# A change to a kernel

A Trainium2 kernel in raw Bass. Each change is traced through the code before it is run; then its result is given, and at the end why.

## The inputs

From the reference program:

~~~python
D_MODEL = 1024
BATCH = 1
SEQ = 256
DEPTH = 2
GRID_W = 64
CTX_LEN = 256
N_MIXERS = 2
Q_BLOCK = 128
NORM_EPS = 1e-6
ROPE_THETA = 10000.0
N_MOD = 6
MLA_HEADS = 8
MLA_Q_RANK = 384
MLA_KV_RANK = 256
MLA_NOPE_DIM = 128
MLA_ROPE_DIM = 64
MLA_V_DIM = 128
GQA_HEADS = 8
GQA_KV_HEADS = 2
GQA_GROUP = GQA_HEADS // GQA_KV_HEADS
GQA_HEAD_DIM = 128
PEER_HEADS = 8
PEER_N_KEYS = 128
PEER_N_EXPERTS = PEER_N_KEYS * PEER_N_KEYS
PEER_KEY_DIM = 256
PEER_HALF_DIM = PEER_KEY_DIM // 2
PEER_TOPK = 16
PEER_CHUNK = 128
kernel_name = 'hybrid_mla_gqa_peer_dit'
_drawn_inputs = setup_inputs
def setup_inputs(seed: int = 0) -> dict:
    key = jax.random.key(seed)
    ks = jax.random.split(key, 64)
    counter = [0]
    def nrm(shape, scale):
        k = ks[counter[0]]
        counter[0] += 1
        return jax.random.normal(k, shape, jnp.float32) * scale
    def gain(n):
        return 1.0 + nrm((n,), 0.02)
    d = D_MODEL
    inp = {
        'x': nrm((BATCH, SEQ, d), 1.0),
        'c': nrm((BATCH, d), 1.0),
        'ctx': nrm((BATCH, CTX_LEN, d), 1.0),
        'c_ctx': nrm((d,), 1.0),
    }
    for i in range(DEPTH):
        pre = 'l%d_' % i
        inp[pre + 'ada_w'] = nrm((d, N_MOD * d), 0.5 * d ** -0.5)
        inp[pre + 'ada_b'] = nrm((N_MOD * d,), 0.01)
        inp[pre + 'norm_mix'] = gain(d)
        inp[pre + 'norm_ffn'] = gain(d)
        if i % N_MIXERS == 0:
            inp[pre + 'mla_w_in'] = nrm((d, MLA_Q_RANK + MLA_KV_RANK + MLA_ROPE_DIM), d ** -0.5)
            inp[pre + 'mla_q_norm'] = gain(MLA_Q_RANK)
            inp[pre + 'mla_w_uq'] = nrm((MLA_Q_RANK, MLA_HEADS * (MLA_NOPE_DIM + MLA_ROPE_DIM)), MLA_Q_RANK ** -0.5)
            inp[pre + 'mla_kv_norm'] = gain(MLA_KV_RANK)
            inp[pre + 'mla_w_ukv'] = nrm((MLA_KV_RANK, MLA_HEADS * (MLA_NOPE_DIM + MLA_V_DIM)), MLA_KV_RANK ** -0.5)
            inp[pre + 'mla_w_o'] = nrm((MLA_HEADS * MLA_V_DIM, d), (MLA_HEADS * MLA_V_DIM) ** -0.5)
        else:
            inp[pre + 'gqa_w_qkv'] = nrm((d, (GQA_HEADS + 2 * GQA_KV_HEADS) * GQA_HEAD_DIM), d ** -0.5)
            inp[pre + 'gqa_q_norm'] = gain(GQA_HEAD_DIM)
            inp[pre + 'gqa_k_norm'] = gain(GQA_HEAD_DIM)
            inp[pre + 'gqa_w_o'] = nrm((GQA_HEADS * GQA_HEAD_DIM, d), (GQA_HEADS * GQA_HEAD_DIM) ** -0.5)
        inp[pre + 'peer_w_query'] = nrm((d, PEER_HEADS * PEER_KEY_DIM), d ** -0.5)
        inp[pre + 'peer_k1'] = nrm((PEER_HEADS, PEER_N_KEYS, PEER_HALF_DIM), PEER_HALF_DIM ** -0.5)
        inp[pre + 'peer_k2'] = nrm((PEER_HEADS, PEER_N_KEYS, PEER_HALF_DIM), PEER_HALF_DIM ** -0.5)
        inp[pre + 'peer_u'] = nrm((PEER_N_EXPERTS, d), d ** -0.5)
        inp[pre + 'peer_v'] = nrm((PEER_N_EXPERTS, d), 1.0)
    inp['norm_out'] = gain(d)
    return inp
def setup_inputs(seed=0):
    import zlib
    import numpy as np
    out = dict(_drawn_inputs(seed))
    spreads = {}
    factors = {'l0_norm_mix': 4.983,
     'l0_mla_q_norm': 7.521,
     'l0_mla_kv_norm': 4.278,
     'l1_ada_b': 2.704,
     'l1_norm_mix': 8.0,
     'l1_gqa_q_norm': 8.0,
     'l1_gqa_k_norm': 8.0,
     'norm_out': 7.697,
     'l1_norm_ffn': 6.757}
    for name, (base, spread) in spreads.items():
        noise = np.random.default_rng([zlib.crc32(name.encode()), seed]).standard_normal(out[name].shape)
        drawn = base * np.exp(spread * noise) if base else spread * noise
        out[name] = __import__('jax').numpy.asarray(drawn.astype(out[name].dtype))
    for name, factor in factors.items():
        out[name] = (out[name] * factor).astype(out[name].dtype)
    return out
~~~

## The kernel

This version passes the check below. Parts that the changes do not touch are left out, as marked.

~~~python
import math
from contextlib import ExitStack
import numpy as np
import concourse.bass as bass
from concourse import mybir
F32, BF16, U32, I32 = mybir.dt.float32, mybir.dt.bfloat16, mybir.dt.uint32, mybir.dt.int32
ALU = mybir.AluOpType
ACT = mybir.ActivationFunctionType
AX = mybir.AxisListType
P = 128
D = 1024
KD = D // P
CTX, SEQ = 256, 256
TOK = CTX + SEQ
NC = TOK // P
CC = CTX // P
EPS = 1e-6
H = 8
NOPE, ROPE = 128, 64
QR, KVR = 384, 256
# ... lines 21 to 65 left out
class Kernel:
# ... lines 67 to 69 left out
    def sem(self, name):
        self.names += 1
        handle = self.nc.alloc_semaphore(name=f"{name}_{self.names}")
        self.phase_sems.append(handle)
        return handle
# ... lines 75 to 84 left out
    def build(self):
        nc = self.nc
        with ExitStack() as ctx:
            self.ctx = ctx
            sb = lambda n, s, d=F32: ctx.enter_context(nc.sbuf_tensor(n, s, d))
# ... lines 90 to 92 left out
            turned = sb("hT", [P, KD * TOK])
# ... lines 94 to 105 left out
    def ada_load_rows(self, layer, i, rows, eng, loaded):
        bias = self.ada_columns(self.dram["ada_b"][layer:layer + 1, :], i)
        for s in range(NQ):
            eng.dma_start(rows[s * Q:s * Q + 2], bias[s].broadcast_to([2, 512])).then_inc(loaded, 16)
# ... lines 110 to 123 left out
    def places(self):
        v = self.view
        A, X, S = self.arena, self.aux, self.small
# ... lines 127 to 148 left out
        self.cs, self.cs_late = v(X, 3584, KD, Q), v(X, 4992, KD, Q)
        self.gcol = v(S, 0, 5)
        self.ident2 = S[:, 8:72]
        self.iota = S[:, 72:88]
        self.iota_i = v(S, 88, TOPK, dtype=I32)
        self.idx = v(S, 104, 4, TOPK, dtype=I32)
# ... lines 155 to 162 stand in the diff
        self.posi = v(S, 440, 2, TOPK, dtype=U32)
        self.sel = v(S, 472, 2, TOPK)
# ... lines 165 to 171 stand in the diff
        self.gkT, self.gV = v(A, 24576, GKV, TOK), v(A, 25600, NC, GKV * P)
        self.w_kv = v(A, 27648, KD, 512)
        self.probs_g, self.pT_g = v(A, 27648, 2, TOK), v(A, 28672, 2, TOK)
        self.qT_g = v(A, 29696, 2, H, P)
        self.w_q_half = [v(A, 2 * D * at, KD, 512) for at in (10, 7)]
        self.w_o_half = [v(A, 2 * D * at, H // 2, D) for at in (2, 4)]
        self.M1, self.M0 = S[:, 312:344], S[:, 576:640]
# ... lines 179 to 182 left out
        self.tables = v(hc, D, 4, 2 * P)
        self.o_g, self.o_late = v(hc, 0, 2, P), v(hc, 0, H, P)
# ... lines 185 to 191 stand in the diff
    def mod_line(self, layer, kd, seg):
        at = layer * MODW + seg * D
        return self.modd[kd:kd + 1, at:at + D]
# ... lines 195 to 221 left out
    def trunk(self):
        nc, d, v, sem = self.nc, self.dram, self.view, self.sem
        self.places()
        self.ring_places()
        x, h, hT_at, bank, ident = self.x, self.h, self.hT_at, self.bank, self.ident
# ... lines 227 to 232 left out
        rope_rows_ctx = v(self.aux, 3328, CC, 2 * ROPE)
# ... lines 234 to 236 left out
        probs_ctx, pT_ctx = v(self.aux, 3840, CC, CTX), v(self.aux, 4352, CC, CTX)
# ... lines 238 to 240 left out
        kn_lat = self.qk[:, 1024:1536]
        h_lat = h[:, CC * D:]
# ... lines 243 to 250 stand in the diff
        steps = LAYERS * ADA_ROUNDS * KD
        self.modd = nc.dram_tensor("mod_rows", (2, LAYERS * MODW), F32, kind="Internal").ap()
# ... lines 253 to 268 left out
        ident_loaded, x_ctx_loaded, c_loaded, silu_done, cs_zero, ada_used, gains_loaded, bank_taken, rows_done, stored = (
            sem(n) for n in ("ident_loaded", "x_ctx_loaded", "c_loaded", "silu_done", "cs_zero", "ada_used", "gains_loaded", "bank_taken", "rows_done", "stored"))
        ada_loaded = [sem(f"ada_loaded{i}") for i in range(8)]
        rows_loaded = [sem(f"bias_loaded{i}") for i in range(2)]
        ctx_rows_loaded = sem("ctx_rows_loaded")
        rstd0_done, m_done, m0_copied, x_lat_loaded, nt_moved = (sem(n) for n in ("rstd0_done", "m_done", "m0_copied", "x_lat_loaded", "nt_moved"))
        w_in_loaded = [sem(f"w_in_loaded{i}") for i in range(2)]
        small_loaded, w_uv_loaded, rope_lat_loaded = (sem(n) for n in ("small_loaded", "w_uv_loaded", "rope_lat_loaded"))
# ... lines 277 to 290 stand in the diff
        iota_done, token, idx_ready, top_ready, gate_done = (sem(n) for n in ("iota_done", "token", "idx_ready", "top_ready", "gate_done"))
        gathered = [sem(f"gathered{i}") for i in range(16)]
        slots_free, dots_done, gelu_done, gate_ready, gid_done, diag_ready, acc_free = (
            sem(n) for n in ("slots_free", "dots_done", "gelu_done", "gate_ready", "gid_done", "diag_ready", "acc_free"))
        chain, warmed, part_used, acc_copied, closed = sem("chain"), sem("warmed"), sem("part_used"), sem("acc_copied"), sem("closed")
        kv_loaded, gqa_loaded, rows1_loaded = (
# ... lines 297 to 306 stand in the diff
            return (2 + hd % 4) if lat else hd % 4
        def head_turn(hd, lat):
# ... lines 309 to 328 left out
        def a_count(c, half):
            return CC * half + c + 1 if c < CC else 2 * c + half + 1
# ... lines 331 to 354 left out
        def raw_of(i):
            what = RAW[i]
            keys = not isinstance(what, str)
            chunk = what if keys else 2 if what[0] == "q" else 3
            return keys, chunk, GKV if keys else 4
# ... lines 360 to 363 left out
        with nc.Block() as block:
            @block.sync
            def _(sp):
# ... lines 367 to 385 left out
                sp.dma_start(x[:, 0:CC], d["tokens"][:, 0:CC]).then_inc(x_ctx_loaded, 16)
# ... lines 387 to 438 left out
                sp.dma_start(self.rope_rows, d["rope_rows"][:, CC:]).then_inc(rope_lat_loaded, 16)
                for j in range(2, 7):
                    job(j)
                sp.wait_ge(v_done, 8)
# ... lines 443 to 466 left out
                for kd in range(2):
                    sp.dma_start(self.mod_rows1[16 * kd:16 * kd + 16, :], self.modd[kd, MODW:MODW + 2 * D].rearrange("(r n) -> r n", n=P)).then_inc(gqa_loaded, 16)
                sp.dma_start(self.gain_g, d["gain_g"].broadcast_to([P, 2 * P]).rearrange("p (a b) -> p a b", a=2)).then_inc(gqa_loaded, 16)
                sp.dma_start(self.rope_g, d["rope_g"][:, CC:]).then_inc(gqa_loaded, 16)
# ... lines 471 to 481 left out
                sp.wait_ge(z_ready, 2)
                for i, seg in enumerate((G_A, SC_F)):
                    sp.dma_start(self.ffn_rows1[i], self.mod_row(1, LAT, seg)).then_inc(rows1_loaded, 16)
                sp.wait_ge(raw_done, 2)
# ... lines 486 to 494 left out
                sp.wait_ge(raw_done, 7)
# ... lines 496 to 498 left out
                sp.wait_ge(ptr_done, 8)
# ... lines 500 to 503 left out
                sp.wait_ge(added, NC + CC)
# ... lines 505 to 508 left out
                for ready, (i, at, width) in enumerate(((0, 0, D), (1, 0, D // 2), (1, D // 2, D // 2))):
                    sp.wait_ge(out_ready, ready + 1)
                    sp.dma_start(self.out[0, i * P:(i + 1) * P, at:at + width], h[:, (CC + i) * D + at:(CC + i) * D + at + width]).then_inc(out_stored, 16)
                sp.wait_ge(out_stored, 48)
# ... lines 513 to 519 stand in the diff
                def store_rows(r):
                    pool.wait_ge(rows_done, r + 1)
# ... lines 522 to 544 left out
                for n in range(SLOTS):
# ... lines 546 to 562 left out
                    if pos == 11 and prior is not None and n >= 64 and prior < 64:
                        pool.wait_ge(hf_ready, NC)
                    elif prior is not None and n >= FIRST * TOPK and prior < FIRST * TOPK and pos in (10, 11, 7, 8):
                        pool.wait_ge(raw_done, 9)
# ... lines 567 to 572 left out
                    elif pos == IN_ROWS:
                        pool.wait_ge(nt_done, 2 * NC)
                    elif pos == 11:
                        pool.wait_ge(hf_ready, CC)
                    elif pos >= 12:
                        pool.wait_ge(hf_ready, NC + CC)
                    elif pos < 4:
                        pool.wait_ge(y_done, 3 + pos)
# ... lines 581 to 584 left out
                    elif pos < 10:
                        pool.wait_ge(a_done, 2 * NC)
                    else:
                        pool.wait_ge(hf_ready, NC)
# ... lines 589 to 593 left out
            def _(pe):
                def ada(n):
# ... lines 596 to 598 left out
                    self.ada_products(bank[0], n % KD, ada_slot(n), self.cs if n < 40 else self.cs_late).then_inc(ada_used, 1)
# ... lines 600 to 631 left out
                def k_proj(hd, lat, b):
                    wk_head = head_views(hd, lat)[1]
                    width = TOK if lat else CTX
# ... lines 635 to 1136 left out
                pe.wait_ge(hf_ready, 2)
                transposes(1, h, (bank[6], bank[7]), ft_done)
                pe.wait_ge(ft_copied, 4)
# ... lines 1140 to 1182 left out
                        fill.run(2 * (n * NG + g) + 1)
            @block.scalar
# ... lines 1185 to 1191 stand in the diff
                def row_copies(c, banks, done, copied, count):
                    for q in range(2):
                        act.wait_ge(done, count + q + 1)
                        nc.scalar.copy(hT_at(slice(4 * q, 4 * q + 4), c * P, P), banks[q][:].rearrange("p (a b) -> p a b", a=4)).then_inc(copied, 1)
                def an_squares(c, banks, junk):
                    act.wait_ge(a_done, a_count(c, 0))
                    if c:
                        act.wait_ge(asq_done, 2 * c)
                    nc.scalar.activation(junk[:, 0:QR], banks[0][:, 0:QR], ACT.Square, accum_out=assq[:, c, 0:1]).then_inc(asq_done, 1)
# ... lines 1201 to 1208 stand in the diff
                    nc.scalar.mul(an[:, QR:QR + KVR], banks[1][:, 0:KVR], arstd[:, c, 1:2]).then_inc(an_scaled, 1)
                def first_rows(kd, stage):
                    cs = slice(CC * kd, CC * kd + CC)
                    if stage == 0:
                        act.wait_ge((x_ctx_loaded, x_lat_loaded)[kd], 16)
# ... lines 1214 to 1221 stand in the diff
                            nc.scalar.mul(h[:, c * D:(c + 1) * D], x[:, c, :], rstd[:, c:c + 1]).then_inc(h_ready, 1)
                def first_copies(c, banks, ks):
                    for k in ks:
                        act.wait_ge(nt_done, 2 * c + k // 4 + 1)
                        nc.scalar.activation(hT_at(k, c * P, P), banks[k // 4][:, k % 4 * P:k % 4 * P + P], ACT.Identity,
                                             bias=first_column(c, 0, k), scale=first_column(c, 1, k)).then_inc(nt_copied, 1)
# ... lines 1228 to 1237 left out
                for c in range(CC):
                    act.wait_ge(v_done, 2 * c + 1)
                    nc.scalar.copy(V[:, c, 0:512], (bank[7], bank[3])[c][:]).then_inc(v_copied, 1)
                    act.wait_ge(v_done, 2 * c + 2)
                    nc.scalar.copy(V[:, c, 512:], (bank[2], bank[4])[c][:]).then_inc(v_copied, 1)
# ... lines 1243 to 1250 left out
                def ctx_exps(u):
# ... lines 1252 to 1254 left out
                    for c in range(CC):
                        nc.scalar.activation(probs_ctx[:, c, :], bank[3][:, c * 256:c * 256 + 256], ACT.Exp,
                                             bias=nbias[:, 2 * u + c:2 * u + c + 1], scale=scale, accum_out=rsum[:, 2 * u + c:2 * u + c + 1]).then_inc(exp_done, 1)
                def ctx_copy_pt(u):
# ... lines 1259 to 1261 left out
                    nc.scalar.copy(pT_ctx, bank[5][:].rearrange("p (a b) -> p a b", a=CC)).then_inc(pt_copied, 1)
# ... lines 1263 to 1270 left out
                nc.scalar.copy(self.cs_late, self.cs).then_inc(silu_done, 1)
                first_rows(1, 0)
                def ffn_norm(c, i=None):
# ... lines 1274 to 1281 stand in the diff
                        act.wait_ge(sc_done, 20)
                    elif c:
# ... lines 1284 to 1305 left out
                def warm_gelu():
# ... lines 1307 to 1309 left out
                    nc.scalar.activation(self.warm, self.iota[:, 0:1], ACT.Gelu).then_inc(warmed, 1)
                def warm_sqrt():
# ... lines 1312 to 1314 left out
                    nc.scalar.activation(self.warm, self.iota[:, 0:1], ACT.Sqrt).then_inc(warmed, 1)
                def warm_exp():
                    act.wait_ge(warmed, warms[0])
                    warms[0] += 1
                    nc.scalar.activation(self.warm, self.iota[:, 0:1], ACT.Exp).then_inc(warmed, 1)
                def gates(m, warm=True):
                    act.wait_ge(top_ready, m + 1)
                    nc.scalar.activation(self.gate[:, m % 4, :], self.top, ACT.Exp, bias=self.nb, accum_out=self.es).then_inc(gate_done, 1)
# ... lines 1323 to 1366 left out
                def lat():
# ... lines 1368 to 1499 left out
                    yield 330
# ... lines 1501 to 1508 stand in the diff
                def z_copies(c, ks):
                    for k in ks:
                        act.wait_ge(zt_done, 2 * c + k // 4 + 1)
                        nc.scalar.activation(hT_at(k, MIX_TO[c], P), bank[6 + k // 4][:, k % 4 * P:k % 4 * P + P], ACT.Identity,
                                             bias=layer_column(c, 0, k), scale=layer_column(c, 1, k)).then_inc(zt_copied, 1)
                def raw_squares(i):
                    keys, c, heads = raw_of(i)
                    act.wait_ge(raw_done, RAW_COUNT[i])
                    if i:
                        act.wait_ge(turned, i)
                    for j in range(heads):
                        last = nc.scalar.activation(raw_temps(i)[1][:, j, :], raw_heads(i)[:, j, :], ACT.Square, accum_out=self.psq[:, i, j:j + 1])
                    last.then_inc(psq_done, 1)
                    if keys and i < 4:
                        nc.scalar.copy(self.gV[:, c, :], bank[RAW_BANK[i]][:, GKV * P:2 * GKV * P]).then_inc(gv_copied, 1)
                def last_values():
                    act.wait_ge(raw_done, 6)
# ... lines 1526 to 1533 stand in the diff
                    src = bank[TURN_BANK[i]][:, 0:heads * P].rearrange("p (a b) -> p a b", b=P)
                    dst = self.gkT[:, :, c * P:(c + 1) * P] if keys else self.qT_g[:, c - CC, 4 * int(RAW[i][1]):4 * int(RAW[i][1]) + 4, :]
                    nc.scalar.copy(dst, src).then_inc(ptr_copied, 1)
                def g_exps(u):
# ... lines 1538 to 1541 left out
                    nc.scalar.activation(self.probs_g[:, u % 2, :], b[:], ACT.Exp, bias=nbias[:, u:u + 1], scale=GQK,
# ... lines 1543 to 1564 left out
                        if u in between:
                            between[u]()
# ... lines 1567 to 1574 stand in the diff
                    act.wait_ge(evac_done, NC)
                    squares(3, zsq_done)
# ... lines 1577 to 1612 left out
                def copy_accumulators(c):
                    if c == 1:
                        act.wait_ge(hf_ready, NC)
# ... lines 1616 to 1669 left out
            def _(dve):
# ... lines 1671 to 1675 left out
                def ada_rows(r):
# ... lines 1677 to 1689 left out
                    first = ((SC_A, None, SC_F)[i] * D - i * ADA) // 512 * Q
                    part = at[first:first + 2 * Q]
                    gain = gains[(2 * Q if i == 0 else 0):(4 * Q if i == 0 else 2 * Q)]
                    nc.vector.scalar_tensor_tensor(out=part, in0=part, scalar=1.0, in1=gain, op0=ALU.add, op1=ALU.mult).then_inc(rows_done, 1)
                def norm_rows(c, scale_row, shift_row, ready):
# ... lines 1695 to 1704 stand in the diff
                    link(nc.vector.tensor_tensor(kr[:, 0, :], b[:, KVR:KVR + ROPE], rope[:, 0:ROPE], ALU.mult))
                    link(nc.vector.tensor_tensor(kr[:, 1, :], b[:, KVR + ROPE:KVR + 2 * ROPE], rope[:, ROPE:2 * ROPE], ALU.mult))
# ... lines 1707 to 1731 stand in the diff
                ada_rows(0)
                dve.wait_ge(m_done, 1)
# ... lines 1734 to 1736 left out
                for c, b in ((0, bank[6]), (1, bank[4])):
                    for k in range(4, KD):
                        dve.wait_ge(nt_done, 2 * c + 2)
                        nc.vector.tensor_scalar(hT_at(k, c * P, P), b[:, k % 4 * P:k % 4 * P + P],
# ... lines 1741 to 1747 stand in the diff
                for c in range(CC):
                    for j in range(6):
                        dve.wait_ge(at_done, 2 * c + j // 3 + 1)
                        src, dst = bank[5 + j // 3][:, (j % 3) * P:(j % 3 + 1) * P], cT[:, j, c * P:(c + 1) * P]
                        if j < 5:
                            nc.vector.tensor_scalar(dst, src, self.gcol[:, j:j + 1], None, ALU.mult).then_inc(at_copied, 1)
                        else:
                            nc.vector.tensor_copy(dst, src).then_inc(at_copied, 1)
                def rotate(dst, b, hd):
                    dve.wait_ge(qn_copied, hd + 1)
                    nc.vector.tensor_tensor(dst, b[:, 256:512], self.rope_cols, ALU.mult).then_inc(qr_copied, 1)
                def ctx_maxima(u):
# ... lines 1760 to 1762 left out
                    nc.vector.tensor_scalar(nbias[:, at], nmax[:, at], scale, None, ALU.mult).then_inc(mx_done, 1)
                def normalise(hd, probs, width):
# ... lines 1765 to 1767 left out
                    nc.vector.tensor_tensor(probs, probs, rinv[:, i:i + 2].unsqueeze(2).broadcast_to([P, 2, width]), ALU.mult).then_inc(p_ready, 1)
# ... lines 1769 to 1787 left out
                def add_half(c, n, b, gate_row, done, value):
                    dve.wait_ge(done, value)
                    xs = x[:, c, 512 * n:512 * n + 512]
                    link(nc.vector.tensor_tensor(b[:], b[:], gate_row[:, 512 * n:512 * n + 512], ALU.mult))
                    link(nc.vector.tensor_tensor(xs, xs, b[:], ALU.add))
                def add_mix(c, banks, gate_row, done, waits):
                    for n in range(2):
                        add_half(c, n, banks[n], gate_row, done, waits[n])
# ... lines 1796 to 1803 stand in the diff
                    link(nc.vector.max(out_v[:, 0:8], src))
                    link(nc.vector.max_index(out_i[:, 0:8], out_v[:, 0:8], src))
# ... lines 1806 to 1866 left out
                def dots(n, g, ks):
                    for o in ks:
# ... lines 1869 to 1872 left out
                        last = nc.vector.tensor_tensor_reduce(
                            out=slot_at(at)[:, 0:D], in0=slot_at(at)[:, 0:D], in1=h[:, c * D:(c + 1) * D], scale=1.0, scalar=0.0,
                            op0=ALU.mult, op1=ALU.add, accum_out=self.a[:, n % 2, k:k + 1])
                        if o == GRP - 1 or o == GRP - 2 and closes(n, g):
                            last.then_inc(dots_done, 1)
                dve.wait_ge(ctx_rows_loaded, 48)
# ... lines 1879 to 1885 stand in the diff
                dve.sem_inc(tops_done, 1)
                dve.wait_ge(stored, 16 * NQ * (LAYERS * ADA_ROUNDS - 1))
# ... lines 1888 to 1892 left out
                add_mix(1, (bank[6], bank[7]), self.mix_rows[:, 0], y_done, (6, 6))
                ffn_rstd(1)
                norm_rows(1, self.mix_rows[:, 1], self.gate_f, hf_ready)
                def add_output(e, stage, other):
                    c = ORDER[e]
                    for m in range(2):
# ... lines 1899 to 1901 left out
                        link(nc.vector.tensor_tensor(part[0:64], bank[m][64:P, :], even[0:64], ALU.add))
                        link(nc.vector.tensor_tensor(part[64:P], bank[2 + m][0:64, :], even[64:P], ALU.add))
                    dve.sem_inc(acc_free, 1)
                    if e % 2 == 0:
                        dve.wait_ge(rows_spread, (1, 5, 7)[e // 2])
# ... lines 1907 to 1915 stand in the diff
                def z_copies(c, ks):
                    for k in ks:
# ... lines 1918 to 1927 stand in the diff
                    link(nc.vector.reciprocal(self.prstd[:, i, 0:heads], self.pstd[:, i, 0:heads]))
                    if keys and i < 4:
                        dve.wait_ge(gv_copied, c + 1)
                    link(nc.vector.tensor_tensor(raw_temps(i)[0], raw_heads(i), self.prstd[:, i, 0:heads].unsqueeze(2).broadcast_to([P, heads, P]), ALU.mult))
                def raw_turn(i):
                    keys, c, heads = raw_of(i)
                    n1, n2, n3 = raw_temps(i)
                    if i:
                        dve.wait_ge(ptr_done, i)
                    if c < CC:
                        nc.vector.tensor_tensor(n3, n1, self.gain_g[:, 1, :].unsqueeze(1).broadcast_to([P, heads, P]), ALU.mult).then_inc(turned, 1)
# ... lines 1939 to 1945 left out
                    nc.vector.tensor_tensor(n3, n3, n2, ALU.add).then_inc(turned, 1)
# ... lines 1947 to 1954 left out
                def g_maxima(u):
# ... lines 1956 to 1958 left out
                    nc.vector.tensor_scalar(nbias[:, u:u + 1], nmax[:, u:u + 1], GQK, None, ALU.mult).then_inc(mx_done, 1)
                def g_normalise(u):
                    dve.wait_ge(exp_done, 4 * H + u + 1)
                    link(nc.vector.reciprocal(rinv[:, u:u + 1], rsum[:, u:u + 1]))
                    nc.vector.tensor_scalar(self.probs_g[:, u % 2, :], self.probs_g[:, u % 2, :], rinv[:, u:u + 1], None, ALU.mult).then_inc(p_ready, 1)
                def g_attention(first, between, behind={}):
                    for u in range(H):
# ... lines 1966 to 1968 left out
                        g_normalise(first + u)
# ... lines 1970 to 1980 stand in the diff
                        dve.wait_ge(rows_spread, 6)
                    for at, width in ((0, D),) if i == NC else ((0, D // 2), (D // 2, D // 2)):
                        nc.vector.scalar_tensor_tensor(out=h[:, c * D + at:c * D + at + width], in0=x[:, c, at:at + width], scalar=rstd[:, c:c + 1],
# ... lines 1984 to 1997 stand in the diff
                    ffn_rstd(2, NC)
                    norm_rows(2, self.ffn_rows1[1], self.ffn_rows1[2], hf_ready)
# ... lines 2000 to 2005 left out
                    def next_tops():
                        dve.wait_ge(sc_done, 19)
# ... lines 2008 to 2014 stand in the diff
                    def rest_chosen():
                        choose(FIRST + 1, 2)
# ... lines 2017 to 2025 left out
                    dve.sem_inc(added, 1)
                    ffn_rstd(3, NC + 1)
                    norm_rows(3, self.ffn_rows1[1], self.ffn_rows1[2], hf_ready)
                def lat():
                    for c, at in ((2, 8), (3, 14)):
# ... lines 2031 to 2037 stand in the diff
                        yield at + 1
                        an_rstd(c)
                    def maxima(hd):
# ... lines 2041 to 2044 left out
                        nc.vector.tensor_scalar(nbias[:, 2 * hd:2 * hd + 2], nmax[:, 2 * hd:2 * hd + 2], scale, None, ALU.mult).then_inc(mx_done, 1)
# ... lines 2046 to 2077 left out
                    norm_rows(2, self.ffn_rows[:, 1], self.ffn_rows[:, 2], hf_ready)
                    add_mix(3, (bank[6], bank[7]), self.ffn_rows[:, 0], part_used, (5, 8))
                    yield 97
# ... lines 2081 to 2095 stand in the diff
                        if i == 1:
                            yield 180
                            dve.wait_ge(zt_done, 4)
# ... lines 2099 to 2187 left out
def kernel(**inputs):
# ... lines 2189 to 2193 left out
    def by_head(w):
        rows, heads, n = w.shape
# ... lines 2196 to 2232 left out
    dram = {k: nc.dram_tensor(f"in_{k}", a.shape, mybir.dt.from_np(a.dtype), kind="ExternalInput").ap() for k, a in arrays.items()}
# ... lines 2234 to 2238 left out
~~~

## The check

Each version is built for the chip and then run in the instruction-level simulator with its race detector on. The run must end, and the outputs must be finite and agree with the reference within bounds. A version can fail by a data race, a semaphore race, a deadlock, NaN or inf, wrong values, a read of memory that it has not written, or a refusal by the build. The simulator fills memory that was never written with NaN and refuses most reads of bytes that still belong to an earlier tile.

## Change 1, to the kernel above

~~~diff
--- before.py
+++ after.py
@@ -155,8 +155,8 @@
         self.gate = v(S, 168, 4, TOPK)
         self.a = v(S, 232, 2, TOPK)
         self.w = v(S, 264, 2, TOPK)
-        self.stat = [v(S, 296 + 4 * i, NC) for i in range(4)]
-        self.an_stat = [v(S, 312 + 8 * i, NC, 2) for i in range(4)]
+        self.stat = [v(S, 296 + 4 * i, NC) for i in range(3)]
+        self.an_stat = [v(S, 312 + 8 * i, NC, 2) for i in range(3)]
         self.soft = [S[:, 344 + 16 * i:360 + 16 * i] for i in range(4)]
         self.top = S[:, 408:424]
         self.pos = v(S, 424, TOPK, dtype=U32)
@@ -165,7 +165,7 @@
         self.indf = v(S, 504, 2, TOPK)
         self.nb, self.es, self.er = S[:, 536:537], S[:, 538:539], S[:, 540:541]
         self.c_cols = v(S, 544, KD, 2)
-        self.warm = S[:, 560:561]
+        self.warm, self.eps = S[:, 560:561], S[:, 561:562]
         self.gid = v(X, 7040, GRP, 64)
         self.OH8 = v(X, 7040, 2 * 8, TOPK).rearrange("p (a b) n -> p a b n", a=2)
         qk, hc = self.qk, self.h
@@ -185,7 +185,7 @@
         self.wq_third, self.keys_third = [v(A, 29696, KD, P), v(qk, 0, KD, P)], v(qk, 1024, 2, NKEY)
         self.ffn_rows1 = [self.x[:, 0, :], self.x[:, 1, :], A[:, 26624:27648]]
         self.out_gain = self.x[:, 0, :]
-        self.psq, self.pvar, self.pstd, self.prstd = (v(S, 576 + 32 * i, 8, 4) for i in range(4))
+        self.psq, self.pstd, self.prstd = (v(S, 576 + 32 * i, 8, 4) for i in range(3))
     def mod_row(self, layer, kd, seg):
         at = layer * MODW + seg * D
         return self.modd[kd:kd + 1, at:at + D].broadcast_to([P, D])
@@ -243,8 +243,8 @@
         def slot_at(at):
             return h_lat if at == IN_ROWS else in_arena[:, at, :]
         probs_lat, pT_lat = v(h_lat, 0, 2, TOK), v(h_lat, 1024, NC, 256)
-        ssq, var, std, rstd = self.stat
-        assq, avar, astd, arstd = self.an_stat
+        ssq, std, rstd = self.stat
+        assq, astd, arstd = self.an_stat
         nmax, nbias, rsum, rinv = self.soft
         Q_BANK, S_BANK = bank[4], bank[5]
         scale = 1.0 / math.sqrt(NOPE + ROPE)
@@ -277,14 +277,14 @@
         w_o_loaded = [sem(f"w_o_loaded{i}") for i in range(2)]
         head_loaded = [sem(f"head_loaded{i}") for i in range(6)]
         part_loaded = [sem(f"part_loaded{i}") for i in range(4)]
-        sq_done, mean_done, sqrt_done, h_ready, nt_done, nt_copied = (
-            sem(n) for n in ("sq_done", "mean_done", "sqrt_done", "h_ready", "nt_done", "nt_copied"))
-        a_done, asq_done, amean_done, asqrt_done, rstd_done, an_scaled, kr_done, an_read, at_done, at_copied, v_done, v_copied = (
-            sem(n) for n in ("a_done", "asq_done", "amean_done", "asqrt_done", "rstd_done", "an_scaled", "kr_done", "an_read", "at_done", "at_copied", "v_done", "v_copied"))
+        sq_done, sqrt_done, h_ready, nt_done, nt_copied = (
+            sem(n) for n in ("sq_done", "sqrt_done", "h_ready", "nt_done", "nt_copied"))
+        a_done, asq_done, asqrt_done, rstd_done, an_scaled, kr_done, an_read, at_done, at_copied, v_done, v_copied = (
+            sem(n) for n in ("a_done", "asq_done", "asqrt_done", "rstd_done", "an_scaled", "kr_done", "an_read", "at_done", "at_copied", "v_done", "v_copied"))
         qp_done, kp_done, qn_copied, qr_copied, kn_copied, s_done, mx_done, exp_done, p_ready, pt_done, pt_copied, pv_done, o_copied = (
             sem(n) for n in ("qp_done", "kp_done", "qn_copied", "qr_copied", "kn_copied", "s_done", "mx_done", "softmax_exp_done", "p_ready", "pt_done", "pt_copied", "pv_done", "o_copied"))
-        y_done, added, fsq_done, fmean_done, fsqrt_done, hf_ready, ft_done, ft_copied = (
-            sem(n) for n in ("y_done", "added", "fsq_done", "fmean_done", "fsqrt_done", "hf_ready", "ft_done", "ft_copied"))
+        y_done, added, fsq_done, fsqrt_done, hf_ready, ft_done, ft_copied = (
+            sem(n) for n in ("y_done", "added", "fsq_done", "fsqrt_done", "hf_ready", "ft_done", "ft_copied"))
         wq_loaded, next_loaded, evac_done = [sem(f"wq_loaded{i}") for i in range(2)], sem("next_loaded"), sem("evac_done")
         keys_loaded, q_done, q_copied, sc_done, tops_done, later_copied, later_done = (
             sem(n) for n in ("keys_loaded", "q_done", "q_copied", "sc_done", "tops_done", "later_copied", "later_done"))
@@ -297,10 +297,10 @@
             sem(n) for n in ("kv_loaded", "gqa_loaded", "rows1_loaded"))
         w_q_loaded, w_o1_loaded = [sem(f"w_q_loaded{i}") for i in range(2)], [sem(f"w_o1_loaded{i}") for i in range(2)]
         m1_copied, line_landed, rows_spread = sem("m1_copied"), sem("line_landed"), sem("rows_spread")
-        zsq_done, zmean_done, zsqrt_done, zrstd_done, z_ready, zt_done, zt_copied = (
-            sem(n) for n in ("zsq_done", "zmean_done", "zsqrt_done", "zrstd_done", "z_ready", "zt_done", "zt_copied"))
-        raw_done, psq_done, pmean_done, psqrt_done, raw_read, turned, ptr_done, ptr_copied, gv_copied = (
-            sem(n) for n in ("raw_done", "psq_done", "pmean_done", "psqrt_done", "raw_read", "turned", "ptr_done", "ptr_copied", "gv_copied"))
+        zsq_done, zsqrt_done, zrstd_done, z_ready, zt_done, zt_copied = (
+            sem(n) for n in ("zsq_done", "zsqrt_done", "zrstd_done", "z_ready", "zt_done", "zt_copied"))
+        raw_done, psq_done, psqrt_done, raw_read, turned, ptr_done, ptr_copied, gv_copied = (
+            sem(n) for n in ("raw_done", "psq_done", "psqrt_done", "raw_read", "turned", "ptr_done", "ptr_copied", "gv_copied"))
         gy_done = sem("gy_done")
         out_ready, out_stored = sem("out_ready"), sem("out_stored")
         def head_buffer(hd, lat):
@@ -513,7 +513,7 @@
             @block.gpsimd
             def _(pool):
                 nc.gpsimd.iota(self.iota_i, pattern=[[1, TOPK]], base=0, channel_multiplier=0).then_inc(iota_done, 1)
-                pool.wait_ge(cs_zero, 4)
+                pool.wait_ge(cs_zero, 5)
                 self.ada_load_rows(0, 0, rows[0], pool, rows_loaded[0])
                 self.ada_load_gains(0, range(NQ), gains, pool, gains_loaded)
                 self.ada_load_rows(0, 1, rows[1], pool, rows_loaded[1])
@@ -1185,7 +1185,7 @@
             def _(act):
                 act.dma_start(self.c_cols, d["c_cols"]).then_inc(c_loaded, 16)
                 act.wait_ge(c_loaded, 16)
-                act.wait_ge(cs_zero, 1)
+                act.wait_ge(cs_zero, 2)
                 nc.scalar.activation(self.cs[:, :, 0:2], self.c_cols, ACT.Silu).then_inc(silu_done, 1)
                 def squares(c, done):
                     nc.scalar.activation(h[:, c * D:(c + 1) * D], x[:, c, :], ACT.Square, accum_out=ssq[:, c:c + 1]).then_inc(done, 1)
@@ -1201,8 +1201,9 @@
                     act.wait_ge(a_done, a_count(c, 1))
                     nc.scalar.activation(junk[:, QR:QR + KVR], banks[1][:, 0:KVR], ACT.Square, accum_out=assq[:, c, 1:2]).then_inc(asq_done, 1)
                 def an_sqrt(c):
-                    act.wait_ge(amean_done, 2 * c + 2)
-                    nc.scalar.activation(astd[:, c, :], avar[:, c, :], ACT.Sqrt).then_inc(asqrt_done, 1)
+                    act.wait_ge(asq_done, 2 * c + 2)
+                    for j, width in enumerate((QR, KVR)):
+                        nc.scalar.activation(astd[:, c, j:j + 1], assq[:, c, j:j + 1], ACT.Sqrt, bias=self.eps, scale=1.0 / width).then_inc(asqrt_done, 1)
                 def an_scale(c, an, banks):
                     act.wait_ge(rstd_done, c + 1)
                     nc.scalar.mul(an[:, 0:QR], banks[0][:, 0:QR], arstd[:, c, 0:1]).then_inc(an_scaled, 1)
@@ -1214,8 +1215,8 @@
                         for c in range(CC * kd, CC * kd + CC):
                             squares(c, sq_done)
                     if stage == 1:
-                        act.wait_ge(mean_done, kd + 1)
-                        nc.scalar.activation(std[:, cs], var[:, cs], ACT.Sqrt).then_inc(sqrt_done, 1)
+                        act.wait_ge(sq_done, CC * kd + CC)
+                        nc.scalar.activation(std[:, cs], ssq[:, cs], ACT.Sqrt, bias=self.eps, scale=1.0 / D).then_inc(sqrt_done, 1)
                     if stage == 2:
                         act.wait_ge(rstd0_done, kd + 1)
                         for c in range(CC * kd, CC * kd + CC):
@@ -1274,8 +1275,8 @@
                     i = c if i is None else i
                     act.wait_ge(added, i + 1)
                     squares(c, fsq_done)
-                    act.wait_ge(fmean_done, i + 1)
-                    nc.scalar.activation(std[:, c:c + 1], var[:, c:c + 1], ACT.Sqrt).then_inc(fsqrt_done, 1)
+                    act.wait_ge(fsq_done, i + 1)
+                    nc.scalar.activation(std[:, c:c + 1], ssq[:, c:c + 1], ACT.Sqrt, bias=self.eps, scale=1.0 / D).then_inc(fsqrt_done, 1)
                 def first_queries(e, c, layer=0):
                     act.wait_ge(q_done, 32 * layer + 2 * c + e + 1 + 2 * (c and layer))
                     if c and layer:
@@ -1501,8 +1502,8 @@
                     out_norm(4, 2)
                     warm_gelu()
                 def z_sqrt(c):
-                    act.wait_ge(zmean_done, c + 1)
-                    nc.scalar.activation(std[:, c:c + 1], var[:, c:c + 1], ACT.Sqrt).then_inc(zsqrt_done, 1)
+                    act.wait_ge(zsq_done, c + 1)
+                    nc.scalar.activation(std[:, c:c + 1], ssq[:, c:c + 1], ACT.Sqrt, bias=self.eps, scale=1.0 / D).then_inc(zsqrt_done, 1)
                 def z_rows(c):
                     act.wait_ge(zrstd_done, c + 1)
                     nc.scalar.mul(h[:, c * D:(c + 1) * D], x[:, c, :], rstd[:, c:c + 1]).then_inc(z_ready, 1)
@@ -1526,8 +1527,8 @@
                     nc.scalar.copy(self.gV[:, 3, :], bank[1][:, GKV * P:2 * GKV * P]).then_inc(gv_copied, 1)
                 def raw_sqrt(i):
                     heads = raw_of(i)[2]
-                    act.wait_ge(pmean_done, i + 1)
-                    nc.scalar.activation(self.pstd[:, i, 0:heads], self.pvar[:, i, 0:heads], ACT.Sqrt).then_inc(psqrt_done, 1)
+                    act.wait_ge(psq_done, i + 1)
+                    nc.scalar.activation(self.pstd[:, i, 0:heads], self.psq[:, i, 0:heads], ACT.Sqrt, bias=self.eps, scale=1.0 / P).then_inc(psqrt_done, 1)
                 def turned_copies(i):
                     keys, c, heads = raw_of(i)
                     act.wait_ge(ptr_done, i + 1)
@@ -1567,8 +1568,8 @@
                 def out_norm(i, c):
                     act.wait_ge(evac_done, i + 1)
                     squares(c, zsq_done)
-                    act.wait_ge(zmean_done, i + 1)
-                    nc.scalar.activation(std[:, c:c + 1], var[:, c:c + 1], ACT.Sqrt).then_inc(zsqrt_done, 1)
+                    act.wait_ge(zsq_done, i + 1)
+                    nc.scalar.activation(std[:, c:c + 1], ssq[:, c:c + 1], ACT.Sqrt, bias=self.eps, scale=1.0 / D).then_inc(zsqrt_done, 1)
                 def second_layer():
                     copy_accumulators(NC - 1)
                     warm_sqrt()
@@ -1695,10 +1696,6 @@
                     hc = h[:, c * D:(c + 1) * D]
                     link(nc.vector.scalar_tensor_tensor(out=hc, in0=x[:, c, :], scalar=rstd[:, c:c + 1], in1=scale_row, op0=ALU.mult, op1=ALU.mult))
                     nc.vector.tensor_tensor(hc, hc, shift_row, ALU.add).then_inc(ready, 1)
-                def an_mean(c):
-                    dve.wait_ge(asq_done, 2 * c + 2)
-                    for j, width in enumerate((QR, KVR)):
-                        nc.vector.tensor_scalar(avar[:, c, j:j + 1], assq[:, c, j:j + 1], 1.0 / width, EPS, ALU.mult, ALU.add).then_inc(amean_done, 1)
                 def an_rope(c, an, b, rope, kr):
                     dve.wait_ge(a_done, a_count(c, 1))
                     dst = an[:, QR + KVR:QR + KVR + ROPE]
@@ -1707,25 +1704,21 @@
                     link(nc.vector.tensor_tensor(dst, kr[:, 0, :], kr[:, 1, :], ALU.add))
                     link(nc.vector.tensor_copy(an[:, QR + KVR + ROPE:2 * HALF], dst))
                 def an_rstd(c):
-                    dve.wait_ge(asqrt_done, c + 1)
+                    dve.wait_ge(asqrt_done, 2 * c + 2)
                     nc.vector.reciprocal(arstd[:, c, :], astd[:, c, :]).then_inc(rstd_done, 1)
                 def an_finish(c):
                     dve.wait_ge(an_scaled, 2 * c + 2)
                     dve.sem_inc(an_read, 1)
+                nc.vector.memset(self.eps, EPS).then_inc(cs_zero, 1)
                 nc.vector.memset(self.cs, 0.0).then_inc(cs_zero, 1)
                 for tile in (rows[0], gains, rows[1]):
                     nc.vector.memset(tile, 0.0).then_inc(cs_zero, 1)
                 dve.wait_ge(iota_done, 1)
                 link(nc.vector.tensor_copy(self.iota, self.iota_i))
-                def first_mean(kd):
-                    cs = slice(CC * kd, CC * kd + CC)
-                    dve.wait_ge(sq_done, CC * kd + CC)
-                    nc.vector.tensor_scalar(var[:, cs], ssq[:, cs], 1.0 / D, EPS, ALU.mult, ALU.add).then_inc(mean_done, 1)
                 def first_rstd(kd):
                     cs = slice(CC * kd, CC * kd + CC)
                     dve.wait_ge(sqrt_done, kd + 1)
                     nc.vector.reciprocal(rstd[:, cs], std[:, cs]).then_inc(rstd0_done, 1)
-                first_mean(0)
                 first_rstd(0)
                 dve.wait_ge(ident_loaded, 16)
                 link(nc.vector.tensor_tensor(self.ident2, ident[:, 0:64], ident[:, 64:P], ALU.add))
@@ -1741,7 +1734,6 @@
                                                 first_column(c, 1, k), first_column(c, 0, k), ALU.mult, ALU.add).then_inc(nt_moved, 1)
                 dve.wait_ge(small_loaded, 48)
                 for c in range(CC):
-                    an_mean(c)
                     an_rope(c, an_ctx[:, c], bank[2 + 2 * c], rope_rows_ctx[:, c], kr_ctx)
                     an_rstd(c)
                     an_finish(c)
@@ -1796,8 +1788,6 @@
                     dve.sem_inc(added, 1)
                 def ffn_rstd(c, i=None):
                     i = c if i is None else i
-                    dve.wait_ge(fsq_done, i + 1)
-                    nc.vector.tensor_scalar(var[:, c:c + 1], ssq[:, c:c + 1], 1.0 / D, EPS, ALU.mult, ALU.add).then_inc(fmean_done, 1)
                     dve.wait_ge(fsqrt_done, i + 1)
                     link(nc.vector.reciprocal(rstd[:, c:c + 1], std[:, c:c + 1]))
                 def top16(out_v, out_i, src, work):
@@ -1879,7 +1869,6 @@
                 add_mix(0, (bank[4], bank[7]), self.mix_rows[:, 0], y_done, (1, 2))
                 ffn_rstd(0)
                 norm_rows(0, self.mix_rows[:, 1], self.gate_f, hf_ready)
-                first_mean(1)
                 dve.wait_ge(sc_done, 1)
                 for side in range(2):
                     tops_now(0, side, 0)
@@ -1907,9 +1896,6 @@
                     link(nc.vector.tensor_tensor(stage, stage, self.gate_f, ALU.mult))
                     link(nc.vector.tensor_tensor(x[:, c, :], x[:, c, :], stage, ALU.add))
                     dve.sem_inc(evac_done, 1)
-                def z_mean(i, c):
-                    dve.wait_ge(zsq_done, i + 1)
-                    nc.vector.tensor_scalar(var[:, c:c + 1], ssq[:, c:c + 1], 1.0 / D, EPS, ALU.mult, ALU.add).then_inc(zmean_done, 1)
                 def z_rstd(i, c):
                     dve.wait_ge(zsqrt_done, i + 1)
                     nc.vector.reciprocal(rstd[:, c:c + 1], std[:, c:c + 1]).then_inc(zrstd_done, 1)
@@ -1918,10 +1904,6 @@
                         dve.wait_ge(zt_done, 2 * c + k // 4 + 1)
                         nc.vector.tensor_scalar(hT_at(k, MIX_TO[c], P), bank[6 + k // 4][:, k % 4 * P:k % 4 * P + P],
                                                 layer_column(c, 1, k), layer_column(c, 0, k), ALU.mult, ALU.add).then_inc(zt_copied, 1)
-                def raw_mean(i):
-                    heads = raw_of(i)[2]
-                    dve.wait_ge(psq_done, i + 1)
-                    nc.vector.tensor_scalar(self.pvar[:, i, 0:heads], self.psq[:, i, 0:heads], 1.0 / P, EPS, ALU.mult, ALU.add).then_inc(pmean_done, 1)
                 def raw_scale(i):
                     keys, c, heads = raw_of(i)
                     dve.wait_ge(psqrt_done, i + 1)
@@ -1970,11 +1952,9 @@
                         if u in behind:
                             behind[u]()
                 def raw_all(i):
-                    raw_mean(i)
                     raw_scale(i)
                     raw_turn(i)
                 def out_rows(i, c):
-                    z_mean(i, c)
                     z_rstd(i, c)
                     dve.wait_ge(zrstd_done, i + 1)
                     if i == NC:
@@ -1984,14 +1964,11 @@
                                                        in1=self.out_gain[:, at:at + width], op0=ALU.mult, op1=ALU.mult).then_inc(out_ready, 1)
                 def second_layer():
                     add_output(NC - 1, *evac_stage(NC - 1))
-                    z_mean(3, 3)
                     z_rstd(3, 3)
-                    raw_mean(3)
                     z_copies(3, range(4, KD))
                     raw_scale(3)
                     raw_turn(3)
                     raw_all(4)
-                    raw_mean(5)
                     g_attention(0, {1: lambda: raw_scale(5), 2: lambda: raw_turn(5)})
                     dve.wait_ge(rows1_loaded, 48)
                     add_mix(2, (bank[4], bank[5]), self.ffn_rows1[0], gy_done, (H, H))
@@ -2008,7 +1985,6 @@
                         for side in range(2):
                             tops(FIRST + 1, side, S_BANK[:, (2 * side + 1) * NKEY:(2 * side + 2) * NKEY])
                         dve.sem_inc(tops_done, 1)
-                    raw_mean(7)
                     def half_turned():
                         raw_turn(7)
                         finish_gates(FIRST)
@@ -2031,7 +2007,6 @@
                         yield at
                         if c == 2:
                             dve.wait_ge(rope_lat_loaded, 32)
-                        an_mean(c)
                         if c == 3:
                             dve.wait_ge(at_done, 6)
                         an_rope(c, an_lat, bank[7], self.rope_rows[:, c - CC], kr_lat)
@@ -2081,15 +2056,11 @@
                     ffn_rstd(3)
                     norm_rows(3, self.ffn_rows[:, 1], self.ffn_rows[:, 2], hf_ready)
                     for i, b in enumerate((132, 152, 196)):
-                        yield b + 2
-                        z_mean(i, i)
                         yield b + 4
                         z_rstd(i, i)
-                        yield b + 12
+                        yield b + 14
                         if i == 0:
                             dve.wait_ge(gqa_loaded, 64)
-                        raw_mean(i)
-                        yield b + 14
                         raw_scale(i)
                         yield b + 15
                         raw_turn(i)
~~~

### Trace

1. The hunks, in order.
 - `places`: `stat` goes from 4 to 3 entries (S 296..308), `an_stat` from 4 to 3 (S 312..336).
 - `self.eps` is new at S 561; `warm` stays at 560.
 - `psq, pstd, prstd` now sit at S 576, 608, 640; `pvar` goes.
 - `trunk` unpacks three names from each list. `mean_done`, `amean_done`, `fmean_done`, `zmean_done`, `pmean_done` go.
 - Pool waits `cs_zero` 5 instead of 4; ACT waits 2 instead of 1.
 - ACT: `an_sqrt`, `first_rows` stage 1, `ffn_norm`, `z_sqrt`, `raw_sqrt`, `out_norm` read the sums directly with `bias=self.eps` and a scale.
 - DVE: `an_mean`, `first_mean`, `z_mean`, `raw_mean` and the mean inside `ffn_rstd` go, with their calls. `an_rstd` waits `2 * c + 2`. A memset of `eps` is added first.
 - DVE `lat`: the yields b+2 and b+12 go; the `gqa_loaded` wait moves to b+14.

2. Layout in S, in columns. `c_cols` is `v(S, 544, KD, 2)`, 16 columns, 544..559. `warm` is 560 and `eps` 561. The next printed region is `M0` at 576. No printed region covers 561, so none of the warm activations, which write `self.warm`, overwrites it. The lines of `places` at 127 to 148 and 179 to 182 are left out; nothing printed puts another tenant there.

3. Do the moved statistics meet a neighbour? `std` moves from 304 to 300 and `rstd` from 308 to 304; widths are NC = 4, so there is no overlap. `astd` is 320..327 and `arstd` 328..335, inside the old range 312..343 that `M1` also covers. `arstd` is still under `M1`, as before, and the last access of `assq` (ACT's Sqrt) precedes `asqrt_done`, then DVE's reciprocal, then `an_scale`. An ordering that protects the read of `arstd` also protects `assq` and `astd`.

4. `M0` is 576..639. `psq` at 576..607 was already on it; 608..639 was `pvar`, written by DVE, and is now `pstd`, written by ACT in `raw_sqrt`. Could DVE still be reading the upper half of `M0`? If `first_column` draws on `M0` (its body is left out), the printed DVE reads are the `nt_moved` copies into hT. `raw_squares(0)` waits `raw_done`, which PE raises after the layer 1 projections, and those need `z_ready` and `zt_done`. The input of those is `x` after the layer 0 mixer, which consumed hT. So the chain nt_moved, PE, mixer, `added`, `evac_done`, z rows, `raw_done` separates them. `raw_sqrt(0)` comes after `raw_squares(0)`'s `psq_done`. Closed on that chain.

5. Who writes `eps` before the first read? `nc.vector.memset(self.eps, EPS).then_inc(cs_zero, 1)` is the first of the memsets; `memset(self.cs, 0.0)` is the second, and three row memsets bring the total to 1+1+3 = 5. ACT executes `act.wait_ge(cs_zero, 2)` before Silu, and every Sqrt with `bias=self.eps` is later on the ACT queue. All five increments come from VectorE, whose queue the Trainium skill (the PSUM page) calls strict FIFO, so value 2 means `eps` and `cs`, not a row tile. Pool's value 5 requires all three row tiles, as 4 did. If a left-out line also waits on `cs_zero`, it cannot be judged.

6. Operand legality. `eps` is [P, 1] fp32 in SBUF, and the Trainium skill (ScalarE: Activation LUTs) allows a `[128,1]` pointer bias with an immediate scale, giving func(scale*in + bias). `std[:, cs]` and `ssq[:, cs]` are two wide with one bias per partition; that is legal and right. Values: sqrt(ssq/1024 + 1e-6), `QR`=384 and `KVR`=256 for the two parts, P=128 for heads. Each equals the old two-instruction form apart from rounding.

7. ACT reads its own accumulator output. That page family warns that a ScalarE accumulator output used next without a semaphore is stale. Each site waits:
 - `first_rows` kd=0 waits `sq_done` 2, kd=1 waits 4, with two increments per kd.
 - `an_sqrt` c=0 waits 2, c=1 waits 4, c=3 waits 8, with two per c.
 - `ffn_norm` waits i+1: c=0 value 1, c=3 value 4, and i=NC, NC+1 values 5 and 6.
 - `z_sqrt` c=0 waits 1; `out_norm(4, 2)` waits 5.
 - `raw_sqrt` i=0 waits 1, i=7 waits 8; `last.then_inc(psq_done, 1)` covers the earlier heads on the in-order queue.
 Every count matches one increment stream from one engine.

8. `an_sqrt` now increments `asqrt_done` twice per c. `an_rstd` waits `2 * c + 2`: 2 for c=0, 4 for c=1, 8 for c=3. The reciprocal over `astd[:, c, :]` reads both columns, and both are counted. The two Sqrts touch separate columns.

9. Can ACT overwrite `std` while DVE still reads the old value, now that the mean handshake is gone? `first_rstd(0)` reads `std[:, 0:2]`; ffn Sqrt c=0 writes column 0 only after `added` 1, raised by DVE after that reciprocal and its linked adds. `z_sqrt(0)` writes column 0 after `zsq_done` 1; its squares need the output added to `x`, which DVE signals by `evac_done` after linked work that follows `link(reciprocal)` in `ffn_rstd(0)`. `out_norm(4, 2)` waits `evac_done` 5, after the ffn read of column 2. `pstd` and `astd` have a fresh slot per index. A later `squares` rewriting `ssq[c]` is behind the Sqrt on ACT and behind a DVE reply to it, so no read is open.

10. Did DVE depend on a removed wait for something else? `first_mean(1)` waited `sq_done` 4, after squares 2 and 3 had scribbled on h. DVE's later uses include slots in `h_lat`. `first_rows(1, 0)` stands on ACT ahead of the definition of `ffn_norm`, so `ffn_rstd(0)`'s `fsqrt_done` 1 comes from a later instruction on the strict FIFO ACT queue. DVE thus still follows those squares. `raw_scale` waits `psqrt_done`, which follows `psq_done`, so the write of junk into `raw_temps(i)[1]` and the bank read are still ahead of DVE's use. `z_rstd` follows `zsq_done` through `zsqrt_done` likewise.

11. Did ACT depend on `mean_done` 2? Stage 1 for kd=1 now waits for `sq_done` 4 instead. It writes only `std[:, 2:4]`, which nobody has read yet; stage 2 writes h only after `rstd0_done` 2. `pmean_done` 6 and 8 gave ACT DVE progress, but `raw_squares(i)` keeps `turned` i and the attention steps keep their own waits.

12. Deadlock: every change removes a wait or replaces a wait on DVE by one on ACT's own earlier instruction. `first_rstd(0)` waits on a Sqrt that needs `sq_done` 2, `cs_zero` 2, Silu and the x load, none behind DVE's later work. The `gqa_loaded` wait at b+14 still precedes `raw_turn(0)` at b+15, which reads `gain_g`. `z_rstd` keeps b+4 and `raw_scale` b+14; the yields still rise: 136, 146, 147.

13. Are stale names left? No printed line still uses `var`, `avar`, `pvar`, `raw_mean`, `z_mean` or the removed semaphores. Left-out lines cannot be examined.

14. Weighing: no fault was found. The riskiest new access is ACT's read of `self.eps` in the first Sqrt, closed by `act.wait_ge(cs_zero, 2)`; next is the ACT write of `pstd` over `M0`, closed by the chain in step 4. The forecast is a pass, with residual doubt in the lines not printed.

Verdict before the run: it passes the check (chance of passing: 88 in 100).

### Result

The version failed with a data race.

~~~text
PsumBankConflict: PSUM bank conflict (core 0): Activation READ(bank2) and the earlier DVE READ(bank2) both use PSUM bank 2, partitions 0-31, and nothing orders them: the earlier instruction is DVE instruction #20 and engine Activation is only synchronized with DVE instructions through #19.
Prior Instruction I-14589 : DVE TensorTensor wait:S[a_done_49]>=3 out=[dt.float32@aux_set+2048:[[7296, 128], [1, 64]]] in=[dt.float32@bank2_set+256:[[512, 128], [1, 64]], dt.float32@aux_set+3328:[[7296, 128], [1, 64]]] op=AluOpType.mult  update:S[chain_119]++1
Current Instruction I-10157 : ACT Activation wait:S[a_done_49]>=3 out=[dt.float32@aux_set+2560:[[7296, 128], [1, 256]], dt.float32@small_set+313:[[704, 128], [1, 1]]] in=[dt.float32@bank2_set:[[512, 128], [1, 256]], 0, 1, 0] func=ActivationFunctionType.Square  update:S[asq_done_50]++1
~~~

## Trying a fix

Activation and DVE read PSUM bank 2 with no order between them. The earlier instruction is the first `tensor_tensor` of `an_rope(0, ...)`: it reads `b[:, KVR:KVR + ROPE]`, offset 256, against the rope rows at aux 3328. The current one is the second Square of `an_squares`, columns 0..255 into `assq[:, 0, 1:2]`, small column 313. Both wait only for `a_done` 3, since `a_count(0, 1)` is 2+0+1. The deleted `an_mean(c)` held DVE at `asq_done` `2 * c + 2` before the rope; `an_rstd`, which now inherits that order, comes after it. A repair must put both squares before the rope's bank reads. The wait at the head of `an_rope` covers every printed call: both context chunks and, in `lat`, bank 7 for chunks 2 and 3.

~~~diff
--- before.py
+++ after.py
@@ -1698,4 +1698,5 @@
                     nc.vector.tensor_tensor(hc, hc, shift_row, ALU.add).then_inc(ready, 1)
                 def an_rope(c, an, b, rope, kr):
+                    dve.wait_ge(asq_done, 2 * c + 2)
                     dve.wait_ge(a_done, a_count(c, 1))
                     dst = an[:, QR + KVR:QR + KVR + ROPE]
~~~

DVE again starts each rope only after the two squares of its chunk, with `asq_done` at 2, 4, 6 and 8. `an_scale` still waits for `rstd_done`, raised behind the linked rope, so its bank reads stay ordered. The squares need nothing from this rope, so no new wait cycle appears. The removed early `raw_mean` calls are the residual risk: their waits may have ordered work on left-out lines, although `raw_scale` still waits behind the squares through `psqrt_done`. Chance of passing: 84 in 100.

The patched version passed the check.

The run confirms that the added `asq_done` wait orders the bank reads in the simulator; the patched version was not run on a chip. The patch cures the fault and keeps change 1 whole. It gives up only the overlap of the rope reads with the squares. The sentence above that a repair must put both squares first is too strict: the message names only the second Square on bank 2, and any order between that Square and the rope's bank reads, the rope first included, would meet the rule. The waits at chunk 1 and in `lat` were not tested apart from the one at chunk 0. The forecast's doubt about the early `raw_mean` waits was a guess at left-out lines, and the pass shows no fault there.

## Why change 1 failed

The rule comes from the message and from the Trainium skill's PSUM page: two engines that access one bank and quadrant at the same time collide, a ScalarE read with a VectorE read included, even at disjoint columns. The kernel before the change kept it through the first line of `an_mean`. On trn2 a collision raises `PSUM_COLLISION`, and the readers mostly get wrong data, so a run on a chip would report an error and could give wrong values if the reads overlap.

The trace in hindsight. Step 10 asked the right question, whether DVE had used a removed wait for something else. It then examined only `first_mean(1)`, `raw_scale` and `z_rstd`. The removed call `an_mean(c)` was never paired with its next neighbour, `an_rope`. Step 8 looked past that neighbour to `an_rstd`, whose wait comes after the rope reads and cannot protect them.

The printed code was enough to raise the suspicion. The call passes `bank[2 + 2 * c]`, and `an_rope` reads columns that adjoin those `an_squares` reads of `banks[1]`, after the same count. The context call of `an_squares` is left out, so that its `banks[1]` is bank 2 is suggested by the code and confirmed only by the message.

The calls in `lat` lose the same wait: for c=2, `a_count(c, 1)` is 6 on both engines. A conflict there is likely, but no run showed one; the patched version has the wait there too.

Step 14's "no fault was found" falls with this. Step 12's "every change" is too wide, since the `cs_zero` counts of Pool and ACT rise and `an_rstd` waits for a higher count; that error is not the cause here.

To carry over. When a block that opens with a wait is removed, take the next instructions on that engine and check all that they read or write against the other engine the wait ordered, unless another wait still orders the two. For a PSUM bank, check this wherever the two share a quadrant of it, even where both only read and the columns are disjoint.
